# A change to a kernel

A Trainium2 kernel in Tile. Each change is traced through the code before it is run; then its result is given, and at the end why.

## The inputs

From the reference program:

~~~python
D_MODEL = 1024
BATCH = 1
SEQ = 512
DEPTH = 2
MLA_HEADS = 8
MLA_NOPE = 64
MLA_ROPE = 32
MLA_V = 64
Q_LORA = 384
KV_LORA = 256
ROPE_BASE = 10000.0
DSA_HEADS = 8
DSA_DIM = 64
IDX_HEADS = 8
IDX_DIM = 32
TOPK_MAX = 256
D_MIX = MLA_HEADS * MLA_V + DSA_HEADS * DSA_DIM
N_EXPERTS = 16
N_GROUPS = 4
EXPERTS_PER_GROUP = N_EXPERTS // N_GROUPS
TOP_K_EXPERTS = 2
GROUP_SCORE_K = 2
D_FF_EXPERT = 512
ALPHA = (2.0 * DEPTH) ** 0.25
BETA = (8.0 * DEPTH) ** -0.25
Q_BLOCK = 128
LN_EPS = 1e-5
RMS_EPS = 1e-6
SPLIT_SIZES = (Q_LORA, KV_LORA, MLA_ROPE, DSA_HEADS * DSA_DIM, DSA_DIM, DSA_DIM,
               IDX_HEADS * IDX_DIM, IDX_DIM, IDX_HEADS)
SPLIT_POINTS = tuple(int(v) for v in np.cumsum(SPLIT_SIZES)[:-1])
IN_COLS = int(sum(SPLIT_SIZES))
DSA_V_START = int(sum(SPLIT_SIZES[:5]))
kernel_name = 'hybrid_mla_dsa_grouped_moe_deepnorm'
_drawn_inputs = setup_inputs
def setup_inputs(seed: int = 0) -> dict:
    key = jax.random.key(seed)
    ks = jax.random.split(key, 20)
    f32 = jnp.float32
    nrm = lambda k, shape, s: jax.random.normal(k, shape, f32) * s
    col_scale = np.ones((IN_COLS,), np.float32)
    col_scale[DSA_V_START:DSA_V_START + DSA_DIM] = BETA
    w_in = nrm(ks[1], (DEPTH, D_MODEL, IN_COLS), D_MODEL ** -0.5) * jnp.asarray(col_scale)
    return {
        'x': jax.random.normal(ks[0], (BATCH, SEQ, D_MODEL), f32),
        'w_in': w_in,
        'q_norm_g': 1.0 + nrm(ks[2], (DEPTH, Q_LORA), 0.02),
        'w_q_up': nrm(ks[3], (DEPTH, Q_LORA, MLA_HEADS * (MLA_NOPE + MLA_ROPE)), Q_LORA ** -0.5),
        'kv_norm_g': 1.0 + nrm(ks[4], (DEPTH, KV_LORA), 0.02),
        'w_uk': nrm(ks[5], (DEPTH, KV_LORA, MLA_HEADS * MLA_NOPE), KV_LORA ** -0.5),
        'w_uv': nrm(ks[6], (DEPTH, KV_LORA, MLA_HEADS * MLA_V), BETA * KV_LORA ** -0.5),
        'w_o': nrm(ks[7], (DEPTH, D_MIX, D_MODEL), BETA * D_MIX ** -0.5),
        'ln1_g': 1.0 + nrm(ks[8], (DEPTH, D_MODEL), 0.02),
        'ln1_b': nrm(ks[9], (DEPTH, D_MODEL), 0.02),
        'router_w': nrm(ks[10], (D_MODEL, N_EXPERTS), D_MODEL ** -0.5),
        'router_bias': nrm(ks[11], (N_EXPERTS,), 0.01),
        'w_gate': nrm(ks[12], (DEPTH, N_EXPERTS, D_MODEL, D_FF_EXPERT), BETA * D_MODEL ** -0.5),
        'w_up': nrm(ks[13], (DEPTH, N_EXPERTS, D_MODEL, D_FF_EXPERT), BETA * D_MODEL ** -0.5),
        'w_down': nrm(ks[14], (DEPTH, N_EXPERTS, D_FF_EXPERT, D_MODEL), BETA * D_FF_EXPERT ** -0.5),
        'ln2_g': 1.0 + nrm(ks[15], (DEPTH, D_MODEL), 0.02),
        'ln2_b': nrm(ks[16], (DEPTH, D_MODEL), 0.02),
    }
def setup_inputs(seed=0):
    import zlib
    import numpy as np
    out = dict(_drawn_inputs(seed))
    spreads = {}
    factors = {'q_norm_g': 8.0, 'kv_norm_g': 8.0, 'router_bias': 3.895}
    for name, (base, spread) in spreads.items():
        noise = np.random.default_rng([zlib.crc32(name.encode()), seed]).standard_normal(out[name].shape)
        drawn = base * np.exp(spread * noise) if base else spread * noise
        out[name] = __import__('jax').numpy.asarray(drawn.astype(out[name].dtype))
    for name, factor in factors.items():
        out[name] = (out[name] * factor).astype(out[name].dtype)
    return out
~~~

## The kernel

This version passes the check below.

~~~python
import numpy as np
from contextlib import ExitStack
import concourse.bass as bass
import concourse.tile as tile
from concourse import mybir
from concourse._compat import with_exitstack
F32 = mybir.dt.float32
BF = mybir.dt.bfloat16
F16 = mybir.dt.float16
F32R = mybir.dt.float32r
I32 = mybir.dt.int32
AF = mybir.ActivationFunctionType
OP = mybir.AluOpType
AX = mybir.AxisListType
L, T, D = 2, 512, 1024
NT = T // 128
NE, FF = 16, 512
ALPHA = (2.0 * L) ** 0.25
CAP = 128
BIG = 1e30
NU4, NU5, NXG, NBIG, NHL = 10, 2, 2, 6, 4
POOL_EVERY = 4
LOWER = 1500
SC_MLA = 96.0 ** -0.5
SC_IDX = 32.0 ** -0.5
SC_IW = 8.0 ** -0.5
T_S, T_IQ, T_DKV, T_KVA, T_QA, T_DQ = 0, 1, 3, 4, 6, 9
N_COLT = 13
_C = {}
_off = 0
for _n, _w in (("id", 128), ("cte", 512), ("cto", 512), ("cm", 512), ("dist", 512),
               ("d0", 128), ("rik", 128), ("rkr", 128), ("rdk", 128), ("ones", 128),
               ("lt", 16), ("gw", 16), ("slot", 128), ("tok2", 4), ("slope", 8)):
    _C[_n] = (_off, _w)
    _off += _w
NCONST = _off
def make_rows():
    t = np.arange(128)[:, None] + 128 * np.arange(NT)[None, :] - 512
    return np.stack([t, 2 * t], axis=1)[..., None].repeat(NE, -1).reshape(128, 2 * NT * NE)
def make_consts():
    c = np.zeros((128, NCONST), np.float32)
    def put(name, a):
        o, w = _C[name]
        c[:, o:o + w] = a
    p = np.arange(128)[:, None]
    j = np.arange(128)[None, :]
    half = 16
    inv = (np.float32(10000.0) ** (-np.arange(half, dtype=np.float32) / np.float32(half))).astype(np.float32)
    ang = (np.arange(T, dtype=np.float32)[None, :] * inv[:, None]).astype(np.float32)
    cos = np.cos(ang).astype(np.float32)
    sin = np.sin(ang).astype(np.float32)
    cos2 = np.concatenate([cos, cos])
    sin2 = np.concatenate([-sin, sin])
    one = np.ones((64, T), np.float32)
    put("id", np.eye(128))
    put("cte", np.concatenate([one, cos2, sin2]))
    put("cto", np.concatenate([cos2, sin2, one]))
    base = p - (np.arange(512)[None, :] - 384)
    put("cm", np.where(base >= 0, 0.0, BIG))
    put("dist", base)
    put("d0", np.where(p >= j, p - j, 1e33))
    put("rik", p == (j % 32))
    put("rkr", (p == 64 + j % 32) | (p == 96 + j % 32))
    put("rdk", p == (j % 64))
    put("ones", 1.0)
    lt = (np.arange(4)[None, :] < np.arange(4)[:, None]).astype(np.float32)
    put("lt", np.broadcast_to(lt.reshape(1, 16), (128, 16)))
    put("gw", np.broadcast_to(np.tile(4.0 - np.arange(4), 4)[None], (128, 16)))
    put("slot", np.broadcast_to(np.arange(128)[None, :] + 1.0, (128, 128)))
    put("tok2", 2 * (p + 128 * np.arange(4)[None, :]))
    put("slope", np.broadcast_to(2.0 ** -(np.arange(8) + 1.0), (128, 8)))
    return c
@with_exitstack
def block_kernel(ctx, tc, xT0, x0, win, wqk, wuv, wo, gvec, lnp, rw, rb, wgu, wdn, consts, stripd, rowsd, out):
    nc = tc.nc
    PS = bass.MemoryType.PSUM
    cst = ctx.enter_context(tc.tile_pool(name="cst", bufs=1))
    big = ctx.enter_context(tc.tile_pool(name="big", bufs=NBIG))
    hlp = ctx.enter_context(tc.tile_pool(name="hlp", bufs=NHL))
    sl = ctx.enter_context(tc.tile_pool(name="sl", bufs=1))
    sm = ctx.enter_context(tc.tile_pool(name="sm", bufs=2))
    psp = ctx.enter_context(tc.tile_pool(name="psp", bufs=1, space=PS))
    drm = ctx.enter_context(tc.tile_pool(name="drm", bufs=1, space=bass.MemoryType.DRAM))
    cn = cst.tile([128, NCONST], F32, name="cn")
    strip = cst.tile([128, 512], BF, name="strip")
    gv = cst.tile([128, L, 21], F32, name="gv")
    rwt = cst.tile([128, 8, NE], F32, name="rwt")
    rbt = cst.tile([128, NE], F32, name="rbt")
    rv = cst.tile([128, 2, NT * NE], F16, name="rv")
    def C(name, a=0, b=None):
        o, w = _C[name]
        return cn[:, o + a:o + (w if b is None else b)]
    ident = C("id")
    def load_consts():
        nc.sync.dma_start(gv, gvec)
        nc.sync.dma_start(cn, consts)
        nc.sync.dma_start(strip, stripd)
        nc.sync.dma_start(rwt, rw)
        nc.sync.dma_start(rv.rearrange("p c m -> p (c m)"), rowsd)
        nc.sync.dma_start(rbt, bass.AP(tensor=rb.tensor, offset=rb.offset, ap=[[0, 128], [1, NE]]))
    XG = [cst.tile([128, D], F32, name=f"xg{i}") for i in range(NXG)]
    for t in XG:
        nc.gpsimd.memset(t, 0.0)
    def u4(name, dt=F32):
        return sl.tile([128, 1024], dt, name=name, tag="u4", bufs=NU4)
    def u4p(name, dt=F32):
        t = u4(name, dt)
        return t[:, :512], t[:, 512:]
    def u5(name):
        return sl.tile([128, 1280], F32, name=name, tag="u5", bufs=NU5)
    def ps(tag):
        return psp.tile([128, 512], F32, name=tag, bufs={"mm": 4, "tr": 2, "pv": 2}[tag])
    def bigt(dt=F32):
        return big.tile([128, 4096], dt, name="big")
    nlo = [0]
    def lo_part(lo, src, hi, sbuf):
        nlo[0] += 1
        e = nc.gpsimd if sbuf and nlo[0] % POOL_EVERY == 0 else nc.vector
        e.tensor_sub(lo, src, hi.bitcast(F32))
    def split(hi, lo, src, sbuf=False):
        nc.scalar.copy(hi, src)
        lo_part(lo, src, hi, sbuf)
    def granule(raw, g):
        t = hlp.tile([128, 2, 1024], F32R, name="hl")
        split(t[:, 0], t[:, 1], raw[:, g * 1024:(g + 1) * 1024], True)
        return t[:, 0], t[:, 1]
    def rsqrt(v, n, tag):
        h = sm.tile([128, n], I32, name=tag + "h")
        nc.vector.tensor_scalar(h, v.bitcast(I32), 1, None, op0=OP.logical_shift_right)
        z = sm.tile([128, n], F32, name=tag + "y")
        nc.vector.tensor_scalar(z.bitcast(I32), h, -1.0, float(0x5f3759df), op0=OP.mult, op1=OP.add)
        for it in range(3):
            a = sm.tile([128, n], F32, name=tag + "a")
            if n == 1:
                nc.vector.scalar_tensor_tensor(a, z, v, z, op0=OP.mult, op1=OP.mult)
            else:
                nc.vector.tensor_mul(a, z, z)
                nc.vector.tensor_mul(a, a, v)
            z2 = sm.tile([128, n], F32, name=tag + "y")
            if it < 2:
                nc.vector.scalar_tensor_tensor(z2, a, (3.0, 12.0)[it], z, op0=OP.subtract, op1=OP.mult)
            else:
                nc.vector.tensor_scalar(a, a, -1.0 / 8192, 3.0 / 32, op0=OP.mult, op1=OP.add)
                nc.vector.tensor_mul(z2, z, a)
            z = z2
        return z
    def layer_norm(z, s0, s1, g, b, out):
        nm = sm.tile([128, 1], F32, name="lnm")
        nc.vector.tensor_scalar(nm, s0, s1, -1.0 / D, op0=OP.add, op1=OP.mult)
        q = sm.tile([128, 1], F32, name="lnq")
        jk = u4("jk")
        nc.scalar.activation(jk, z, AF.Square, bias=nm, accum_out=q)
        nc.vector.scalar_tensor_tensor(out, z, nm, g, op0=OP.add, op1=OP.mult)
        v = sm.tile([128, 1], F32, name="lnv")
        nc.vector.tensor_scalar(v, q, 1.0 / D, 1e-5, op0=OP.mult, op1=OP.add)
        r = rsqrt(v, 1, "ln")
        nc.vector.scalar_tensor_tensor(out, out, r, b, op0=OP.mult, op1=OP.add)
        return nm, r
    def transpose4(src, c0):
        p = ps("tr")
        for k in range(4):
            nc.tensor.transpose(p[:, k * 128:(k + 1) * 128], src[:, c0 + k * 128:c0 + (k + 1) * 128], ident)
        return p
    def ln_params(l, i):
        r = []
        for k in (2 * i, 2 * i + 1):
            t = u4("lnp")
            a = lnp[l, k]
            nc.sync.dma_start(t, bass.AP(tensor=a.tensor, offset=a.offset, ap=[[0, 128], [1, D]]))
            r.append(t)
        return r
    xdr = [drm.tile([T, D], F32, name=f"xdr{l}") for l in range(L)]
    ydr = [drm.tile([2 * T, D], F32, name=f"ydr{l}") for l in range(L)]
    x1d = drm.tile([T, D], F32, name="x1d")
    def mm3(p, wh, wl, xh, xl, first, last):
        n = len(wh)
        for k in range(n):
            nc.tensor.matmul(p, wh[k], xh[k], start=(first and k == 0), stop=False)
            nc.tensor.matmul(p, wh[k], xl[k], start=False, stop=False)
        for k in range(n):
            nc.tensor.matmul(p, wl[k], xh[k], start=False, stop=(last and k == n - 1))
    def load_win(l, s, wraw):
        w = bigt()
        n = min(4, N_COLT - 4 * s) * 1024
        nc.sync.dma_start(w[:, :n], win[l, :, 4 * s * 1024:4 * s * 1024 + n])
        wraw[s] = w
    def attention(l, xh, xl, wraw, x_dram):
        xh = xh.rearrange("p (k t) -> p k t", k=8)
        xl = xl.rearrange("p (k t) -> p k t", k=8)
        def raw(s):
            if s not in wraw:
                load_win(l, s, wraw)
            return wraw[s]
        def proj(ct):
            th, tl = granule(raw(ct // 4), ct % 4)
            if ct + 2 < N_COLT:
                raw((ct + 2) // 4)
            wh = [th[:, k * 128:(k + 1) * 128] for k in range(8)]
            wl = [tl[:, k * 128:(k + 1) * 128] for k in range(8)]
            p = ps("mm")
            mm3(p, wh, wl, [xh[:, k, :] for k in range(8)], [xl[:, k, :] for k in range(8)], True, True)
            return p
        ke, ko = u4p("ke")
        p = proj(T_S)
        S, SR = u4p("S")
        nc.scalar.copy(S, p)
        nc.vector.tensor_mul(SR[64:128], p[64:128], C("cte")[64:128])
        iq = u4p("iq")
        for i in range(2):
            p = proj(T_IQ + i)
            nc.scalar.copy(iq[i], p)
        p = proj(T_DKV)
        dkv, sq2 = u4p("dkv")
        nc.scalar.copy(dkv, p)
        ik4, dk2 = u4p("kk")
        p = ps("mm")
        nc.tensor.matmul(p, C("rik"), S, start=True, stop=True)
        nc.scalar.copy(ik4, p)
        p = ps("mm")
        nc.tensor.matmul(p, C("rkr")[64:128], SR[64:128], start=True, stop=True)
        nc.scalar.copy(ke[64:128], p[64:128])
        nc.scalar.copy(ko[0:64], p[0:64])
        p = ps("mm")
        nc.tensor.matmul(p, C("rdk"), dkv, start=True, stop=True)
        nc.scalar.copy(dk2, p)
        dvt = sm.tile([128, NT, 64], F32, name="dvt", bufs=1)
        iwt = sm.tile([128, NT, 8], F32, name="iwt", bufs=1)
        p = transpose4(dkv, 0)
        nc.scalar.copy(dvt, p.rearrange("p (a b) -> p a b", a=NT)[:, :, 64:128])
        p = transpose4(S, 0)
        nc.scalar.activation(iwt, p.rearrange("p (a b) -> p a b", a=NT)[:, :, 32:40], AF.Copy, scale=SC_IW)
        DDt = u4("dd")
        DD3 = sm.tile([128, 128], F32, name="dd3", bufs=1)
        DD = [[C("d0")], [DDt[:, 0:256]], [DDt[:, 256:640]], [DDt[:, 640:1024], DD3]]
        for i in range(1, NT):
            n = 128 * (i + 1)
            acc, work = u4p("aw")
            rel = None
            for h in range(8):
                p = ps("mm")
                b = 32 * (h % 4)
                nc.tensor.matmul(p[:, :n], iq[h // 4][b:b + 32, i * 128:(i + 1) * 128], ik4[b:b + 32, :n],
                                 start=True, stop=True)
                if h % 2 == 0:
                    rel = u4p("rel")
                r = rel[h % 2]
                nc.scalar.activation(r[:, :n], p[:, :n], AF.Relu, scale=SC_IDX)
                w = iwt[:, i, h:h + 1]
                if h == 0:
                    nc.vector.scalar_tensor_tensor(acc[:, :n], r[:, :n], w, C("cm", 384 - 128 * i),
                                                   op0=OP.mult, op1=OP.subtract)
                else:
                    nc.vector.scalar_tensor_tensor(acc[:, :n], r[:, :n], w, acc[:, :n],
                                                   op0=OP.mult, op1=OP.add)
            keep = tc.cur_priority
            tc.cur_priority = keep + LOWER
            src = acc
            for _ in range(16):
                m8 = sm.tile([128, 8], F32, name="m8")
                nc.vector.max(m8, src[:, :n])
                nc.vector.match_replace(work[:, :n], m8, src[:, :n], -3e38)
                src = work
            nc.vector.tensor_tensor(work[:, :n], work[:, :n], acc[:, :n], op=OP.is_equal)
            o = 0
            for dd in DD[i]:
                w = dd.shape[1]
                nc.vector.scalar_tensor_tensor(dd, work[:, o:o + w], 1e33,
                                               C("dist", 384 - 128 * i + o, 384 - 128 * i + o + w),
                                               op0=OP.mult, op1=OP.add)
                o += w
            tc.cur_priority = keep
        kvg = u4p("kvg")
        sqk = u4p("sqk")
        for i in range(2):
            p = proj(T_KVA + i)
            nc.scalar.activation(kvg[i], p, AF.Copy, scale=gv[:, l, 3 + i:4 + i])
            nc.scalar.activation(sqk[i], p, AF.Square)
        nc.gpsimd.tensor_add(sqk[0], sqk[0], sqk[1])
        qg01 = u4p("qg01")
        qg2, dgt = u4p("qg2")
        qg = [qg01[0], qg01[1], qg2]
        sqq = list(u4p("sqq")) + [sq2]
        for i in range(3):
            p = proj(T_QA + i)
            nc.scalar.activation(qg[i], p, AF.Copy, scale=gv[:, l, i:i + 1])
            nc.scalar.activation(sqq[i], p, AF.Square)
            if i:
                nc.gpsimd.tensor_add(sqq[0], sqq[0], sqq[i])
        p = ps("pv")
        for j, q in enumerate((sqk[0], sqq[0])):
            for t in range(NT):
                nc.tensor.matmul(p[:, j * 4 + t:j * 4 + t + 1], q[:, t * 128:(t + 1) * 128], C("ones", 0, 1),
                                 start=True, stop=True)
        ms = sm.tile([128, 8], F32, name="ms")
        nc.vector.tensor_scalar(ms[:, 0:4], p[:, 0:4], 1.0 / 256, 1e-6, op0=OP.mult, op1=OP.add)
        nc.vector.tensor_scalar(ms[:, 4:8], p[:, 4:8], 1.0 / 384, 1e-6, op0=OP.mult, op1=OP.add)
        rs = rsqrt(ms, 8, "rms")
        bc = []
        for j, f in ((0, 1.0), (1, -SC_MLA)):
            p = ps("pv")
            for t in range(NT):
                dg = dgt[:, t * 128:(t + 1) * 128]
                nc.vector.tensor_scalar(dg, ident, rs[:, j * 4 + t:j * 4 + t + 1], f, op0=OP.mult, op1=OP.mult)
                nc.tensor.matmul(p[:, t * 128:(t + 1) * 128], C("ones"), dg, start=True, stop=True)
            bc.append(p)
        ckv = kvg
        for i in range(2):
            nc.vector.tensor_mul(ckv[i], kvg[i], bc[0])
        cte, cto = u4p("ct")
        nc.vector.tensor_mul(cte, C("cte"), bc[1])
        nc.vector.tensor_mul(cto, C("cto"), bc[1])
        wq = bigt()
        nc.sync.dma_start(wq, wqk[l])
        wqu = wq[:, :3072].rearrange("p (h k m) -> p h k m", h=8, k=3)
        wuk = wq[:, 3072:].rearrange("p (k m) -> p k m", k=2)
        wv = u4("wv").rearrange("p (k m) -> p k m", k=2)
        nc.sync.dma_start(wv, wuv[l])
        dqV = bigt().rearrange("p (a b) -> p a b", a=8)
        for i in range(4):
            p = proj(T_DQ + i)
            nc.scalar.activation(dqV[:, i, :], p, AF.Copy, scale=-0.125)
        for t in range(NT):
            p = ps("mm")
            for k in range(2):
                nc.tensor.matmul(p, ckv[k][:, t * 128:(t + 1) * 128], wv[:, k, :], start=(k == 0), stop=(k == 1))
            nc.scalar.copy(dqV[:, 4 + t, :], p)
        ch, cl = bigt(F32R), bigt(F32R)
        ptb = bigt()
        npt = [0]
        PTO = [0, 512, 896, 1152]
        PO = [0, 128, 384, 768]
        def softmax_T(score, mask):
            o = (npt[0] % 3) * 1280
            npt[0] += 1
            pt = ptb[:, o:o + 1280]
            mn = sm.tile([128, NT], F32, name="mn")
            su = sm.tile([128, NT], F32, name="su")
            P = u5("P")
            for i in range(NT):
                n = 128 * (i + 1)
                p = ps("mm")
                score(p[:, :n], i, n)
                e = P[:, PO[i]:PO[i] + n]
                nc.vector.tensor_tensor_reduce(out=e, in0=p[:, :n], in1=mask(i, n), scale=1.0, scalar=3e38,
                                               op0=OP.add, op1=OP.min, accum_out=mn[:, i:i + 1])
                nc.scalar.activation(e, e, AF.Exp, bias=mn[:, i:i + 1], scale=-1.0, accum_out=su[:, i:i + 1])
            rc = sm.tile([128, NT], F32, name="rc")
            nc.vector.reciprocal(rc, su)
            for i in range(NT):
                n = 128 * (i + 1)
                e = P[:, PO[i]:PO[i] + n]
                nc.vector.tensor_scalar(e, e, rc[:, i:i + 1], None, op0=OP.mult)
            for kb in range(NT):
                p = ps("tr")
                for i in range(kb, NT):
                    nc.tensor.transpose(p[:, (i - kb) * 128:(i - kb + 1) * 128],
                                        P[:, PO[i] + kb * 128:PO[i] + (kb + 1) * 128], ident)
                w = 512 - 128 * kb
                nc.scalar.copy(pt[:, PTO[kb]:PTO[kb] + w], p[:, :w])
            return pt
        def pv(pts, val, j):
            p = ps("pv")
            for kb in range(NT):
                for s in range(2):
                    nc.tensor.matmul(p[s * 64:(s + 1) * 64, kb * 128:], val(s, kb),
                                     pts[s][:, PTO[kb]:PTO[kb] + 512 - 128 * kb],
                                     start=(kb == 0), stop=(kb == NT - 1), skip_group_check=True)
            split(ch[:, j * 512:(j + 1) * 512], cl[:, j * 512:(j + 1) * 512], p)
        for hp in range(4):
            p = ps("mm")
            for k in range(2):
                nc.tensor.matmul(p, wuk[:, k, hp * 128:(hp + 1) * 128], ckv[k], start=(k == 0), stop=(k == 1))
            nc.scalar.copy(ke[0:64], p[0:64])
            nc.scalar.copy(ko[64:128], p[64:128])
            pts = []
            q2 = u4p("q")
            for s in range(2):
                h = 2 * hp + s
                p = ps("mm")
                for k in range(3):
                    nc.tensor.matmul(p, wqu[:, h, k, :], qg[k], start=(k == 0), stop=(k == 2))
                q = q2[s]
                nc.vector.tensor_mul(q, p, cto if s else cte)
                kk = ko if s else ke
                def score(o, i, n):
                    nc.tensor.matmul(o, q[:, i * 128:(i + 1) * 128], kk[:, :n], start=True, stop=True)
                pts.append(softmax_T(score, lambda i, n: C("cm", 384 - 128 * i)))
            pv(pts, lambda s, kb: dqV[:, 4 + kb, (2 * hp + s) * 64:(2 * hp + s + 1) * 64], hp)
        for hp in range(4):
            pts = []
            for s in range(2):
                h = 2 * hp + s
                b = 64 * s
                def score(o, i, n):
                    nc.tensor.matmul(o, dqV[b:b + 64, hp, i * 128:(i + 1) * 128], dk2[b:b + 64, :n],
                                     start=True, stop=True)
                mt = {}
                def mask(i, n):
                    if i % 2 == 0:
                        mt[0] = u4("mh")
                    o = 0 if i % 2 == 0 else 128 * i
                    m = mt[0][:, o:o + n]
                    c = 0
                    for dd in DD[i]:
                        w = dd.shape[1]
                        nc.gpsimd.tensor_tensor(m[:, c:c + w], dd, C("slope", h, h + 1).to_broadcast([128, w]),
                                                op=OP.mult)
                        c += w
                    return m
                pts.append(softmax_T(score, mask))
            pv(pts, lambda s, kb: dvt[:, kb, :], 4 + hp)
        ch = ch.rearrange("p (k t) -> p k t", k=8)
        cl = cl.rearrange("p (k t) -> p k t", k=8)
        wos = []
        for i in range(2):
            w = bigt()
            nc.sync.dma_start(w, wo[l, i])
            if i == 0:
                wos += [granule(w, j) for j in range(4)]
            else:
                for a in range(2):
                    t = bigt(F32R)
                    for b in range(2):
                        th, tl = (t[:, (2 * b + c) * 1024:(2 * b + c + 1) * 1024] for c in range(2))
                        split(th, tl, w[:, (2 * a + b) * 1024:(2 * a + b + 1) * 1024], True)
                        wos.append((th, tl))
        g, b = ln_params(l, 0)
        wgb = sm.tile([128, 8, 2, NE], F32, name="wgb", bufs=1)
        for j in range(2):
            nc.gpsimd.tensor_tensor(wgb[:, :, j, :], rwt,
                                    gv[:, l, 5 + 8 * j:13 + 8 * j][:, :, None].to_broadcast([128, 8, NE]), op=OP.mult)
        p = ps("pv")
        for k in range(8):
            nc.tensor.matmul(p[:, :2 * NE], C("ones"), wgb[:, k], start=(k == 0), stop=(k == 7))
        c01 = sm.tile([128, 2 * NE], F32, name="c01", bufs=1)
        nc.scalar.copy(c01, p[:, :2 * NE])
        pre = {("gu", 0): load_gu(l, 0)}
        R = route_tiles()
        lg = sm.tile([128, NT * NE], F32, name="lg", bufs=1)
        for t in range(NT):
            lastt = t == NT - 1
            z = u4("z")
            nc.sync.dma_start(z, x_dram[t * 128:(t + 1) * 128, :])
            ss = sm.tile([128, 2], F32, name="lns")
            pp = [ps("mm"), ps("mm")]
            for ii in ((0,), (1,)) if lastt else ((0, 1),):
                for k in range(8):
                    wh, wl = wos[k]
                    xa, xb = (x[:, k, t * 128:(t + 1) * 128] for x in (ch, cl))
                    for x, w, first, last in ((xa, wh, k == 0, False), (xa, wl, False, False), (xb, wh, False, k == 7)):
                        for i in ii:
                            nc.tensor.matmul(pp[i], x, w[:, i * 512:(i + 1) * 512], start=first, stop=last)
            if lastt:
                pre["gu", 1] = load_gu(l, 1)
            xt = u4p("xt")
            pl = ps("pv")
            for i in range(2):
                zi = z[:, i * 512:(i + 1) * 512]
                nc.vector.scalar_tensor_tensor(zi, zi, ALPHA, pp[i], op0=OP.mult, op1=OP.add,
                                               accum_out=ss[:, i:i + 1])
            x1 = u4("x1")
            nm, rs = layer_norm(z, ss[:, 0:1], ss[:, 1:2], g, b, x1)
            st = (nc.sync if t >= 2 else nc.scalar).dma_start(xdr[l][t * 128:(t + 1) * 128, :], x1)
            for i in range(2):
                nc.scalar.copy(xt[i], transpose4(z, 512 * i))
                for k in range(4 * i, 4 * i + 4):
                    nc.tensor.matmul(pl[:, :NE], xt[i][:, (k % 4) * 128:(k % 4 + 1) * 128], wgb[:, k, 0, :],
                                     start=(k == 0), stop=(k == 7))
            lt = lg[:, t * NE:(t + 1) * NE]
            nc.vector.scalar_tensor_tensor(lt, c01[:, :NE], nm, pl[:, :NE], op0=OP.mult, op1=OP.add)
            nc.vector.scalar_tensor_tensor(lt, lt, rs, c01[:, NE:], op0=OP.mult, op1=OP.add)
            if t == NT - 2:
                route(R, lg, 0, NT - 1)
        with tc.issue_after(st.ins):
            pre["wd", 0] = load_wd(l, 0)
            pre["gu", 2] = load_gu(l, 2)
        route(R, lg, NT - 1, NT)
        return R, pre
    def load_gu(l, e):
        ws = []
        for k in range(2):
            w = bigt()
            nc.sync.dma_start(w, wgu[l, e, :, 4096 * k:4096 * (k + 1)])
            ws.append(w)
        return ws
    def load_wd(l, e):
        w = bigt()
        nc.sync.dma_start(w, wdn[l, e])
        return w
    def route_tiles():
        W = NT * NE
        R = {n: sm.tile([128, W], F32, name="r_" + n, bufs=1) for n in ("pos", "a2", "gm")}
        R["sel"] = sm.tile([128, W], BF, name="r_sel", bufs=1)
        R["gates"] = sm.tile([128, 2 * NT], F32, name="r_gates", bufs=1)
        R["cmi"] = sm.tile([128, 1], I32, name="r_cmi", bufs=1)
        R["rv"] = sm.tile([128, NT * NE], F16, name="r_rv", bufs=1)
        R["scr"] = u4("route")
        R["o"] = 0
        return R
    def route(R, lg, ta, tb):
        n = tb - ta
        W = n * NE
        cs = slice(ta * NE, tb * NE)
        def st(m=W):
            t = R["scr"][:, R["o"]:R["o"] + m]
            R["o"] += m
            return t
        def tok(t):
            return t.rearrange("p (t e) -> p t e", t=n)
        def v4(t):
            return t.rearrange("p (g a b) -> p g a b", a=4, b=4)
        def v16(t):
            return t.rearrange("p (g a) -> p g a", a=16)
        G = 4 * n
        gm = R["gm"][:, cs]
        sel = R["sel"][:, cs]
        bia = st()
        nc.scalar.activation(gm, lg[:, cs], AF.Tanh, scale=0.5)
        nc.vector.tensor_scalar(gm, gm, 0.5, 0.5, op0=OP.mult, op1=OP.add)
        nc.vector.tensor_add(tok(bia), tok(gm), rbt[:, None, :].to_broadcast([128, n, NE]))
        b4 = bia.rearrange("p (g j) -> p g j", j=4)
        pr = st(G * 6).rearrange("p (g j) -> p g j", j=6)
        nc.vector.tensor_add(pr[:, :, 0:3], b4[:, :, 0:3], b4[:, :, 1:4])
        nc.vector.tensor_add(pr[:, :, 3:5], b4[:, :, 0:2], b4[:, :, 2:4])
        nc.vector.tensor_add(pr[:, :, 5:6], b4[:, :, 0:1], b4[:, :, 3:4])
        gs = st(G)
        nc.vector.reduce_max(gs, pr, axis=AX.X)
        gs4 = gs.rearrange("p (t g) -> p t g", t=n)
        mx = st(n)
        nc.vector.reduce_max(mx, gs4, axis=AX.X)
        ge = st(G)
        ge4 = ge.rearrange("p (t g) -> p t g", t=n)
        nc.vector.tensor_tensor(ge4, gs4, mx[:, :, None].to_broadcast([128, n, 4]), op=OP.is_equal)
        nc.vector.tensor_mul(ge, ge, C("gw", 0, G))
        nc.vector.reduce_max(mx, ge4, axis=AX.X)
        nc.vector.tensor_tensor(ge4, ge4, mx[:, :, None].to_broadcast([128, n, 4]), op=OP.is_equal)
        t1, t2 = st(4 * W), st(4 * W)
        lt = C("lt")[:, None, :].to_broadcast([128, G, 16])
        bj = b4[:, :, :, None].to_broadcast([128, G, 4, 4])
        bi = b4[:, :, None, :].to_broadcast([128, G, 4, 4])
        nc.vector.tensor_tensor(v4(t1), bi, bj, op=OP.is_ge)
        nc.vector.tensor_tensor(v4(t2), bi, bj, op=OP.is_gt)
        nc.vector.tensor_mul(v16(t1), v16(t1), lt)
        nc.vector.tensor_max(t1, t1, t2)
        rk = st()
        nc.vector.reduce_sum(rk, t1.rearrange("p (a b) -> p a b", b=4), axis=AX.X)
        nc.vector.scalar_tensor_tensor(sel.rearrange("p (g j) -> p g j", j=4), rk.rearrange("p (g j) -> p g j", j=4),
                                       1.5, ge[:, :, None].to_broadcast([128, G, 4]), op0=OP.is_lt, op1=OP.mult)
        pc = ps("pv")
        for t in range(ta, tb):
            o = (t - ta) * NE
            for u in range(t + 1):
                nc.tensor.matmul(pc[:, o:o + NE], strip[:, 128:256] if u < t else strip[:, 0:128],
                                 R["sel"][:, u * NE:(u + 1) * NE], start=(u == 0), stop=(u == t))
        nc.vector.tensor_mul(R["pos"][:, cs], pc[:, :W], sel)
        R["t1"] = t1
    def route_rest(R):
        W = NT * NE
        sel, gm, a2 = R["sel"], R["gm"], R["a2"]
        scr = u4("route2")
        t1, ws = scr[:, :4 * W], scr[:, 4 * W:4 * W + NT]
        def tok(t):
            return t.rearrange("p (t e) -> p t e", t=NT)
        lt = C("lt")[:, None, :].to_broadcast([128, 16, 16])
        s4 = sel.rearrange("p (g j) -> p g j", j=4)
        nc.vector.tensor_tensor(t1.rearrange("p (g a b) -> p g a b", a=4, b=4),
                                s4[:, :, None, :].to_broadcast([128, 16, 4, 4]),
                                s4[:, :, :, None].to_broadcast([128, 16, 4, 4]), op=OP.mult)
        t16 = t1.rearrange("p (g a) -> p g a", a=16)
        nc.vector.tensor_mul(t16, t16, lt)
        nc.vector.reduce_sum(a2, t1.rearrange("p (a b) -> p a b", b=4), axis=AX.X)
        nc.vector.tensor_add(R["rv"], rv[:, 1], a2)
        cmx = scr[:, 4 * W + NT:4 * W + NT + 1]
        nc.vector.reduce_max(cmx, R["pos"], axis=AX.X)
        pm = ps("tr")
        nc.tensor.transpose(pm[0:1, 0:128], cmx, ident)
        cm1 = scr[:, 4 * W + NT + 1:4 * W + NT + 2]
        nc.vector.reduce_max(cm1[0:1], pm[0:1, 0:128], axis=AX.X)
        nc.vector.tensor_copy(R["cmi"][0:1], cm1[0:1])
        nc.vector.tensor_mul(gm, gm, sel)
        nc.vector.reduce_sum(ws, tok(gm), axis=AX.X)
        nc.vector.reciprocal(ws, ws)
        nc.vector.scalar_tensor_tensor(tok(gm), tok(gm), 0.5, ws[:, :, None].to_broadcast([128, NT, NE]),
                                       op0=OP.mult, op1=OP.mult)
        t2 = scr[:, 5 * W:6 * W]
        nc.vector.tensor_mul(t1[:, :W], gm, a2)
        nc.vector.reduce_sum(R["gates"][:, NT:], tok(t1[:, :W]), axis=AX.X)
        nc.vector.tensor_sub(t2, gm, t1[:, :W])
        nc.vector.reduce_sum(R["gates"][:, :NT], tok(t2), axis=AX.X)
    def silu_mul(h, pg, pu):
        nc.scalar.activation(h, pg, AF.Tanh, scale=0.5)
        nc.vector.scalar_tensor_tensor(h, h, 1.0, pg, op0=OP.add, op1=OP.mult)
        nc.vector.tensor_mul(h, h, pu)
    def ffn_plain(l, e, xg):
        def piece(w, k):
            t = u4("wp")
            nc.sync.dma_start(t, w[l, bass.ds(e, 1), :, k * 1024:(k + 1) * 1024].rearrange("o p m -> p (o m)"))
            return t
        xt = u4p("xt")
        for i in range(2):
            nc.scalar.copy(xt[i], transpose4(xg, 512 * i))
        pg, pu = ps("mm"), ps("mm")
        for k in range(8):
            lhs = xt[k // 4][:, (k % 4) * 128:(k % 4 + 1) * 128]
            w = piece(wgu, k)
            nc.tensor.matmul(pg, lhs, w[:, :FF], start=(k == 0), stop=(k == 7))
            nc.tensor.matmul(pu, lhs, w[:, FF:], start=(k == 0), stop=(k == 7))
        h, hT = u4p("h")
        silu_mul(h, pg, pu)
        nc.scalar.copy(hT, transpose4(h, 0))
        py = [ps("pv"), ps("pv")]
        for k in range(4):
            w = piece(wdn, k)
            for i in range(2):
                nc.tensor.matmul(py[i], hT[:, k * 128:(k + 1) * 128], w[:, i * 512:(i + 1) * 512],
                                 start=(k == 0), stop=(k == 3))
        for i in range(2):
            nc.scalar.copy(xg[:, i * 512:(i + 1) * 512], py[i])
    def experts(l, r, pre):
        scat = []
        st = {}
        def fetch(e):
            oh = sm.tile([128, NT, 128], F16, name="oh")
            pos = r["pos"].rearrange("p (t e) -> p t e", t=NT)[:, :, e:e + 1]
            nc.vector.tensor_tensor(oh, C("slot")[:, None, :].to_broadcast([128, NT, 128]),
                                    pos.to_broadcast([128, NT, 128]), op=OP.is_equal)
            ii = sm.tile([128, 2], I32, name="ii", bufs=4)
            xg = XG[e % NXG]
            st[e] = dict(xg=xg, ii=ii, oh=oh)
            index(e, 0)
            nc.gpsimd.indirect_dma_start(out=xg, out_offset=None, in_=xdr[l],
                                         in_offset=bass.IndirectOffsetOnAxis(ap=ii[:, 0:1], axis=0),
                                         bounds_check=T - 1, oob_is_err=False)
        def index(e, j):
            p = ps("pv")
            for t in range(NT):
                m = (r["rv"] if j else rv[:, 0])[:, t * NE + e:t * NE + e + 1]
                nc.tensor.matmul(p[:, 0:1], st[e]["oh"][:, t, :], m, start=(t == 0), stop=(t == NT - 1))
            nc.vector.tensor_scalar(st[e]["ii"][:, j:j + 1], p[:, 0:1], (512.0, 1024.0)[j], None, op0=OP.add)
        def rows_T(e, i):
            if i == 0:
                st[e]["x"] = u4("xh", F32R), u4("xl", F32R)
            xh, xl = st[e]["x"]
            p = transpose4(st[e]["xg"], 512 * i)
            split(xh[:, i * 512:(i + 1) * 512], xl[:, i * 512:(i + 1) * 512], p)
        def gate_up(e, between):
            xh, xl = st[e]["x"]
            pg, pu = ps("mm"), ps("mm")
            for k in range(8):
                if k in between:
                    between[k]()
                wh, wl = granule(pre["gu", e][k // 4], k % 4)
                a, b = xh[:, k * 128:(k + 1) * 128], xl[:, k * 128:(k + 1) * 128]
                for x, w, last in ((a, wh, False), (b, wh, False), (a, wl, k == 7)):
                    nc.tensor.matmul(pg, x, w[:, :512], start=(k == 0 and x is a and w is wh), stop=last)
                    nc.tensor.matmul(pu, x, w[:, 512:], start=(k == 0 and x is a and w is wh), stop=last)
            h = u4("h")[:, :512]
            silu_mul(h, pg, pu)
            st[e]["h"] = h
        def h_T(e):
            p = transpose4(st[e]["h"], 0)
            hh, hl = u4p("hT", F32R)
            split(hh, hl, p)
            st[e]["hT"] = (hh, hl)
        def down(e):
            hh, hl = st[e]["hT"]
            py = [ps("pv"), ps("pv")]
            for k in range(4):
                wh, wl = granule(pre["wd", e], k)
                a, b = hh[:, k * 128:(k + 1) * 128], hl[:, k * 128:(k + 1) * 128]
                for x, w, last in ((a, wh, False), (b, wh, False), (a, wl, k == 3)):
                    for i in range(2):
                        nc.tensor.matmul(py[i], x, w[:, i * 512:(i + 1) * 512],
                                         start=(k == 0 and x is a and w is wh), stop=last)
            y = u4("y")
            for i in range(2):
                nc.scalar.copy(y[:, i * 512:(i + 1) * 512], py[i])
            s = nc.gpsimd.indirect_dma_start(out=ydr[l], in_=y, in_offset=None,
                                             out_offset=bass.IndirectOffsetOnAxis(ap=st[e]["ii"][:, 1:2], axis=0),
                                             bounds_check=2 * T - 1, oob_is_err=False)
            for o in scat:
                tc.declare_no_dep(s.ins, o.ins, reason="rows of other tokens")
            scat.append(s)
        fetch(0)
        fetch(1)
        route_rest(r)
        index(0, 1)
        index(1, 1)
        overflow(l, r)
        rows_T(0, 0)
        rows_T(0, 1)
        for e in range(NE):
            between = {}
            if e:
                between[2] = lambda: h_T(e - 1)
            if e + 1 < NE:
                between[5] = lambda: rows_T(e + 1, 0)
                between[6] = lambda: rows_T(e + 1, 1)
            if e + 2 < NE:
                between[7] = lambda: (fetch(e + 2), index(e + 2, 1))
            gate_up(e, between)
            if e:
                down(e - 1)
            if e + 1 < NE and ("wd", e + 1) not in pre:
                pre["wd", e + 1] = load_wd(l, e + 1)
            if e + 3 < NE:
                pre["gu", e + 3] = load_gu(l, e + 3)
        gb = ln_params(l, 1)
        wraw = {}
        if l + 1 < L:
            for i in range(2):
                load_win(l + 1, i, wraw)
        h_T(NE - 1)
        down(NE - 1)
        return gb, wraw
    def overflow(l, r):
        cnt = nc.values_load(r["cmi"][0:1, 0:1], min_val=0, max_val=T,
                             skip_runtime_bounds_check_because="a count of at most T tokens")
        od = drm.tile([NE, 128, NT], F32, name=f"od{l}")
        with tc.If(cnt > CAP):
            W = NT * NE
            scr = u4("oscr")
            ov, de = scr[:, :W], scr[:, W:2 * W]
            om = scr[:, 2 * W:3 * W].rearrange("p (e m) -> p e m", e=NE)
            nc.vector.tensor_scalar(ov, r["pos"], float(CAP) + 0.5, None, op0=OP.is_gt)
            d3 = de.rearrange("p (t e) -> p t e", t=NT)
            nc.vector.tensor_add(d3, r["a2"].rearrange("p (t e) -> p t e", t=NT),
                                 C("tok2")[:, :, None].to_broadcast([128, NT, NE]))
            nc.vector.tensor_scalar(de, de, -4096.0, None, op0=OP.add)
            nc.vector.tensor_mul(de, de, ov)
            nc.vector.tensor_scalar(de, de, 4096.0, None, op0=OP.add)
            nc.vector.tensor_copy(om, de.rearrange("p (t e) -> p e t", t=NT))
            nc.sync.dma_start(od.rearrange("e p m -> p e m"), om)
            with tc.For_i(0, NE, 1) as e:
                oe = sm.tile([128, NT], F32, name="o_oe", bufs=1)
                nc.sync.dma_start(oe, od[bass.ds(e, 1)].rearrange("o p m -> p (o m)"))
                oi = sm.tile([128, NT], I32, name="o_oi", bufs=1)
                nc.vector.tensor_copy(oi, oe)
                for t in range(NT):
                    xr = u4("xr")
                    nc.sync.dma_start(xr, xdr[l][t * 128:(t + 1) * 128, :])
                    ffn_plain(l, e, xr)
                    nc.gpsimd.indirect_dma_start(out=ydr[l],
                                                 out_offset=bass.IndirectOffsetOnAxis(ap=oi[:, t:t + 1], axis=0),
                                                 in_=xr, in_offset=None, bounds_check=2 * T - 1, oob_is_err=False)
    def combine(l, r, g, b):
        last = l == L - 1
        xh, xl = (None, None) if last else (bigt(F32R), bigt(F32R))
        ga = r["gates"]
        ys, xs = [], []
        for t in range(NT):
            xr = u4("xr")
            nc.sync.dma_start(xr, xdr[l][t * 128:(t + 1) * 128, :])
            xs.append(xr)
        for t in range(NT):
            if t % 2 == 0:
                yt = bigt()
            y = yt[:, (t % 2) * 2048:(t % 2 + 1) * 2048]
            nc.sync.dma_start(y, ydr[l][2 * t * 128:2 * (t + 1) * 128, :].rearrange("(p a) d -> p (a d)", a=2))
            ys.append(y)
        for t in range(NT):
            z, y0, y1 = xs[t], ys[t][:, :D], ys[t][:, D:]
            g0, g1 = ga[:, t:t + 1], ga[:, NT + t:NT + t + 1]
            nc.scalar.mul(z, z, ALPHA)
            if t == 0:
                nc.vector.scalar_tensor_tensor(z, y0, g0, z, op0=OP.mult, op1=OP.add)
            else:
                nc.scalar.activation(y0, y0, AF.Copy, scale=g0)
                nc.gpsimd.tensor_add(z, z, y0)
            ss = sm.tile([128, 1], F32, name="cs")
            nc.vector.scalar_tensor_tensor(z, y1, g1, z, op0=OP.mult, op1=OP.add, accum_out=ss)
            layer_norm(z, ss, 0.0, g, b, z)
            if last:
                nc.scalar.dma_start(out[t * 128:(t + 1) * 128, :], z)
            else:
                nc.scalar.dma_start(x1d[t * 128:(t + 1) * 128, :], z)
                for i in range(2):
                    p = transpose4(z, 512 * i).rearrange("p (a b) -> p a b", a=4)
                    c = (slice(None), slice(4 * i, 4 * i + 4), slice(t * 128, (t + 1) * 128))
                    split(xh.rearrange("p (k t) -> p k t", k=8)[c], xl.rearrange("p (k t) -> p k t", k=8)[c], p)
        return xh, xl
    xf, xh, xl = bigt(), bigt(F32R), bigt(F32R)
    w0 = bigt()
    for i in range(4):
        c = slice(i * 1024, (i + 1) * 1024)
        nc.sync.dma_start(xf[:, c], xT0[:, c])
        nc.sync.dma_start(w0[:, c], win[0, :, c])
        split(xh[:, c], xl[:, c], xf[:, c], True)
    load_consts()
    src = x0
    wraw = {0: w0}
    for l in range(L):
        r, pre = attention(l, xh, xl, wraw, src)
        (g, b), wraw = experts(l, r, pre)
        xh, xl = combine(l, r, g, b)
        src = x1d
def layouts(a):
    c = np.ascontiguousarray
    x = a["x"].reshape(T, D)
    w = a["w_in"]
    qa, kva, kr, dq, dk, dv, iq, ik, iw = np.split(w, np.cumsum([384, 256, 32, 512, 64, 64, 256, 32]), axis=2)
    sw = np.concatenate([kr[:, :, 16:], kr[:, :, :16]], axis=2)
    pad = np.zeros((L, D, 24), w.dtype)
    cols = np.concatenate([ik, iw, pad, kr, sw, iq, dk, dv, kva, qa, dq], axis=2)
    win = c(cols.reshape(L, 8, 128, N_COLT, 128).transpose(0, 2, 3, 1, 4)).reshape(L, 128, N_COLT * 1024)
    q = a["w_q_up"].reshape(L, 384, 8, 96)
    heads = []
    for h in range(8):
        nope, rope = q[:, :, h, :64], q[:, :, h, 64:]
        swap = np.concatenate([rope[..., 16:], rope[..., :16]], axis=2)
        heads.append(np.concatenate([rope, swap, nope] if h % 2 else [nope, rope, swap], axis=2))
    wqu = np.stack(heads, axis=2).reshape(L, 3, 128, 8, 128).transpose(0, 2, 3, 1, 4).reshape(L, 128, 3072)
    wuk = a["w_uk"].reshape(L, 2, 128, 512).transpose(0, 2, 1, 3).reshape(L, 128, 1024)
    gv = np.concatenate([a["q_norm_g"].reshape(L, 3, 128), a["kv_norm_g"].reshape(L, 2, 128),
                         a["ln1_g"].reshape(L, 8, 128), a["ln1_b"].reshape(L, 8, 128)], axis=1)
    lnp = np.stack([a["ln1_g"], a["ln1_b"], a["ln2_g"], a["ln2_b"]], axis=1)
    gu = np.concatenate([a["w_gate"].reshape(L, NE, 8, 128, FF), a["w_up"].reshape(L, NE, 8, 128, FF)], axis=4)
    return {
        "xT0": c(x.T.reshape(8, 128, T).transpose(1, 0, 2)).reshape(128, 8 * T),
        "x0": c(x),
        "win": win,
        "wqk": c(np.concatenate([wqu, wuk], axis=2)),
        "wuv": c(a["w_uv"].reshape(L, 2, 128, 512).transpose(0, 2, 1, 3)),
        "wo": c(a["w_o"].reshape(L, 2, 4, 128, D).transpose(0, 1, 3, 2, 4)).reshape(L, 2, 128, 4096),
        "gvec": c(gv.transpose(2, 0, 1)),
        "lnp": c(lnp),
        "rw": c(a["router_w"].reshape(8, 128, NE).transpose(1, 0, 2)),
        "rb": c(a["router_bias"].reshape(1, NE)),
        "wgu": c(gu.transpose(0, 1, 3, 2, 4)).reshape(L, NE, 128, 8 * 1024),
        "wdn": c(a["w_down"].reshape(L, NE, 4, 128, D).transpose(0, 1, 3, 2, 4)).reshape(L, NE, 128, 4096),
        "consts": make_consts(),
        "stripd": (np.arange(512)[None, :] >= np.arange(128)[:, None]).astype(mybir.dt.np(BF)),
        "rowsd": make_rows().astype(mybir.dt.np(F16)),
    }
def kernel(**inputs):
    import concourse.bacc as bacc
    from concourse.bass_utils import run_bass_kernel_spmd
    nc = bacc.Bacc("TRN2", target_bir_lowering=False, num_devices=1)
    arrays = layouts({k: np.asarray(v) for k, v in inputs.items()})
    args = [nc.dram_tensor(n, v.shape, mybir.dt.from_np(v.dtype), kind="ExternalInput").ap()
            for n, v in arrays.items()]
    args.append(nc.dram_tensor("out_0_dram", (1, T, D), F32, kind="ExternalOutput").ap()
                .rearrange("b t d -> (b t) d"))
    with tile.TileContext(nc) as tc:
        block_kernel(tc, *args)
    r = run_bass_kernel_spmd(nc, [arrays], core_ids=[0])
    return r.results[0]["out_0_dram"]
~~~

## The check

Each version is built for the chip and then run in the instruction-level simulator with its race detector on. The run must end, and the outputs must be finite and agree with the reference within bounds. A version can fail by a data race, a semaphore race, a deadlock, NaN or inf, wrong values, a read of memory that it has not written, or a refusal by the build. The simulator fills memory that was never written with NaN and refuses most reads of bytes that still belong to an earlier tile. Tile gives a tile its slot at its first write; tiles of one tag take their slots in the order in which the code first writes them, while other ready work may be reordered; a deadlock over slots is found when the kernel is built. The race detector takes semaphore waits and drains, with what follows from them, as order. Queue order serves between TensorE's matmuls and transposes, except in the row-tile case below; on another engine it does not order a compute instruction's write after an earlier compute instruction's read, whatever the distance. It also counts as data races, when nothing orders them, two engines on one PSUM bank and 32-partition quadrant, reads included; two matmuls from different row tiles of one tiling mode into one bank and quadrant; and two Pool instructions in which different Q7 cores both read or both write the same 16 partitions, the cores being counted from each operand's start partition. A wait on an engine's compute instruction covers its earlier compute instructions. Most reads of SBUF or PSUM bytes last written under another tensor's name are refused, padding included.

## Change 1, to the kernel above

~~~diff
--- before.py
+++ after.py
@@ -18,7 +18,7 @@
 ALPHA = (2.0 * L) ** 0.25
 CAP = 128
 BIG = 1e30
-NU4, NU5, NXG, NBIG, NHL = 10, 2, 2, 6, 4
+NU4, NU5, NBIG, NHL = 12, 2, 6, 4
 POOL_EVERY = 4
 LOWER = 1500
 SC_MLA = 96.0 ** -0.5
@@ -98,9 +98,6 @@
         nc.sync.dma_start(rwt, rw)
         nc.sync.dma_start(rv.rearrange("p c m -> p (c m)"), rowsd)
         nc.sync.dma_start(rbt, bass.AP(tensor=rb.tensor, offset=rb.offset, ap=[[0, 128], [1, NE]]))
-    XG = [cst.tile([128, D], F32, name=f"xg{i}") for i in range(NXG)]
-    for t in XG:
-        nc.gpsimd.memset(t, 0.0)
     def u4(name, dt=F32):
         return sl.tile([128, 1024], dt, name=name, tag="u4", bufs=NU4)
     def u4p(name, dt=F32):
@@ -161,13 +158,15 @@
         for k in range(4):
             nc.tensor.transpose(p[:, k * 128:(k + 1) * 128], src[:, c0 + k * 128:c0 + (k + 1) * 128], ident)
         return p
+    last_load, last_mask = [None], [None]
     def ln_params(l, i):
         r = []
-        for k in (2 * i, 2 * i + 1):
-            t = u4("lnp")
-            a = lnp[l, k]
-            nc.sync.dma_start(t, bass.AP(tensor=a.tensor, offset=a.offset, ap=[[0, 128], [1, D]]))
-            r.append(t)
+        with tc.issue_after(last_load[0]):
+            for k in (2 * i, 2 * i + 1):
+                t = u4("lnp")
+                a = lnp[l, k]
+                nc.sync.dma_start(t, bass.AP(tensor=a.tensor, offset=a.offset, ap=[[0, 128], [1, D]]))
+                r.append(t)
         return r
     xdr = [drm.tile([T, D], F32, name=f"xdr{l}") for l in range(L)]
     ydr = [drm.tile([2 * T, D], F32, name=f"ydr{l}") for l in range(L)]
@@ -182,7 +181,7 @@
     def load_win(l, s, wraw):
         w = bigt()
         n = min(4, N_COLT - 4 * s) * 1024
-        nc.sync.dma_start(w[:, :n], win[l, :, 4 * s * 1024:4 * s * 1024 + n])
+        last_load[0] = nc.sync.dma_start(w[:, :n], win[l, :, 4 * s * 1024:4 * s * 1024 + n]).ins
         wraw[s] = w
     def attention(l, xh, xl, wraw, x_dram):
         xh = xh.rearrange("p (k t) -> p k t", k=8)
@@ -275,7 +274,7 @@
             p = proj(T_KVA + i)
             nc.scalar.activation(kvg[i], p, AF.Copy, scale=gv[:, l, 3 + i:4 + i])
             nc.scalar.activation(sqk[i], p, AF.Square)
-        nc.gpsimd.tensor_add(sqk[0], sqk[0], sqk[1])
+        anchor = nc.gpsimd.tensor_add(sqk[0], sqk[0], sqk[1]).ins
         qg01 = u4p("qg01")
         qg2, dgt = u4p("qg2")
         qg = [qg01[0], qg01[1], qg2]
@@ -310,11 +309,12 @@
         nc.vector.tensor_mul(cte, C("cte"), bc[1])
         nc.vector.tensor_mul(cto, C("cto"), bc[1])
         wq = bigt()
-        nc.sync.dma_start(wq, wqk[l])
+        last_load[0] = nc.sync.dma_start(wq, wqk[l]).ins
         wqu = wq[:, :3072].rearrange("p (h k m) -> p h k m", h=8, k=3)
         wuk = wq[:, 3072:].rearrange("p (k m) -> p k m", k=2)
         wv = u4("wv").rearrange("p (k m) -> p k m", k=2)
-        nc.sync.dma_start(wv, wuv[l])
+        with tc.issue_after(last_load[0]):
+            nc.sync.dma_start(wv, wuv[l])
         dqV = bigt().rearrange("p (a b) -> p a b", a=8)
         for i in range(4):
             p = proj(T_DQ + i)
@@ -403,8 +403,10 @@
                     c = 0
                     for dd in DD[i]:
                         w = dd.shape[1]
-                        nc.gpsimd.tensor_tensor(m[:, c:c + w], dd, C("slope", h, h + 1).to_broadcast([128, w]),
-                                                op=OP.mult)
+                        with tc.issue_after(anchor):
+                            last_mask[0] = nc.gpsimd.tensor_tensor(m[:, c:c + w], dd,
+                                                                   C("slope", h, h + 1).to_broadcast([128, w]),
+                                                                   op=OP.mult)
                         c += w
                     return m
                 pts.append(softmax_T(score, mask))
@@ -414,7 +416,7 @@
         wos = []
         for i in range(2):
             w = bigt()
-            nc.sync.dma_start(w, wo[l, i])
+            last_load[0] = nc.sync.dma_start(w, wo[l, i]).ins
             if i == 0:
                 wos += [granule(w, j) for j in range(4)]
             else:
@@ -427,6 +429,7 @@
         g, b = ln_params(l, 0)
         wgb = sm.tile([128, 8, 2, NE], F32, name="wgb", bufs=1)
         for j in range(2):
+          with tc.issue_after(anchor):
             nc.gpsimd.tensor_tensor(wgb[:, :, j, :], rwt,
                                     gv[:, l, 5 + 8 * j:13 + 8 * j][:, :, None].to_broadcast([128, 8, NE]), op=OP.mult)
         p = ps("pv")
@@ -452,6 +455,7 @@
                             nc.tensor.matmul(pp[i], x, w[:, i * 512:(i + 1) * 512], start=first, stop=last)
             if lastt:
                 pre["gu", 1] = load_gu(l, 1)
+                pre["xg"] = xg_tile(), xg_tile()
             xt = u4p("xt")
             pl = ps("pv")
             for i in range(2):
@@ -476,6 +480,11 @@
             pre["gu", 2] = load_gu(l, 2)
         route(R, lg, NT - 1, NT)
         return R, pre
+    def xg_tile():
+        t = u4("xg")
+        with tc.issue_after(last_mask[0].ins):
+            nc.gpsimd.memset(t, 0.0)
+        return t
     def load_gu(l, e):
         ws = []
         for k in range(2):
@@ -485,7 +494,7 @@
         return ws
     def load_wd(l, e):
         w = bigt()
-        nc.sync.dma_start(w, wdn[l, e])
+        last_load[0] = nc.sync.dma_start(w, wdn[l, e]).ins
         return w
     def route_tiles():
         W = NT * NE
@@ -625,7 +634,7 @@
             nc.vector.tensor_tensor(oh, C("slot")[:, None, :].to_broadcast([128, NT, 128]),
                                     pos.to_broadcast([128, NT, 128]), op=OP.is_equal)
             ii = sm.tile([128, 2], I32, name="ii", bufs=4)
-            xg = XG[e % NXG]
+            xg = pre["xg"][e % 2]
             st[e] = dict(xg=xg, ii=ii, oh=oh)
             index(e, 0)
             nc.gpsimd.indirect_dma_start(out=xg, out_offset=None, in_=xdr[l],
@@ -750,7 +759,8 @@
         ys, xs = [], []
         for t in range(NT):
             xr = u4("xr")
-            nc.sync.dma_start(xr, xdr[l][t * 128:(t + 1) * 128, :])
+            with tc.issue_after(last_load[0]):
+                nc.sync.dma_start(xr, xdr[l][t * 128:(t + 1) * 128, :])
             xs.append(xr)
         for t in range(NT):
             if t % 2 == 0:
~~~

### Trace

1. Hunks in order.
- `NU4` goes from 10 to 12 and `NXG` goes away.
- The two `cst` tiles `XG` and their start-of-kernel memsets are removed.
- `last_load` and `last_mask` are new lists, and `ln_params` loads go under `issue_after(last_load[0])`.
- `load_win`, the `wqk` load, the `wo` loads and `load_wd` record `.ins`.
- `anchor` names the Pool add on `sqk`.
- The `wv` load is ordered after the `wqk` load.
- Mask multiplies are ordered after `anchor`, and the last one is kept in `last_mask`. The `wgb` multiplies are ordered after `anchor`.
- At `lastt`, two `xg_tile()` calls take u4 tiles with Pool memsets, ordered after the last mask.
- `fetch` uses `pre["xg"][e % 2]`.
- `combine` orders its `xr` loads after `last_load`.

2. Space. Removed: 2 × 1024 × 4 = 8192 bytes per partition. Added: two u4 slots of 4096 bytes, also 8192. Growth is zero.

3. Names. `NXG` and `XG` were read only in the removed lines and in `fetch`, which is changed. `xg_tile` is a closure defined before `attention` is called at the bottom. `pre` reaches `fetch` as an argument of `experts`. The key "xg" does not clash with the test `("wd", e + 1) not in pre`. The two-space `with` in the `wgb` loop sits at column 10 and its body at 12, so it parses.

4. Are the anchors ever None, or of the wrong kind? `last_load` holds `.ins` objects. Its first reader is the `wv` load, just after the `wqk` assignment. `last_mask` holds the returned instruction, and `xg_tile` takes `.ins` from it, after all eight DSA heads have set it. `anchor` is already `.ins`. All match the form `tc.issue_after(st.ins)`. The engines match too: sync anchors for sync loads, Pool anchors for Pool work.

5. Are the xg bytes written under their own name before the first read? The gather for e=0 leaves rows whose index is 512 (sum 0 plus 512.0, above `bounds_check=T - 1`) untouched. `rows_T` then reads all 128 rows. `nc.gpsimd.memset(t, 0.0)` covers [128, 1024] in full, once per layer, on the same tile object. For e=2 the untouched rows hold expert 0's rows or zeros, both finite. The scatter indices of such rows come from `ii[:, 1]` = 1024, above 2T-1 = 1023, so they are dropped. No NaN gets in by this way.

6. Is memset before gather ordered, and gather before the next reads? Both write one tracked tile, so Tile emits the wait for write after write. In trip e, `between[7]` issues `fetch(e+2)`, which writes xg[e%2]. Its last readers are the transposes of `rows_T(e)`, traced in trip e-1. For e=13, `fetch(15)` writes xg[1], read by `rows_T(13)` in trip 12, and `rows_T(15)` comes in trip 14. All are tile accesses in code order, as they must be for tracking.

7. Does the slot under xg carry another owner's pending access? Its former tenants (masks, q, z, jk and so on) are released only after all accessors, and the memset is the first write that takes the slot. Pool masks and the memset both start at partition 0, so one Q7 core serves the same 16 partitions in both. No cross-core pair appears.

8. Slots at the end of attention. With 12 slots, trip t=3 can hold lnp ×2, the `route` scratch, z(3), xg ×2, jk, x1 and xt: nine. Older tiles of t=2 can remain, but their remaining readers (transposes, xdr store, logit matmuls) need no later u4 tile. The memset of xg precedes jk(3), x1(3) and xt(3) in first-write order. It waits for a slot, for its turn in first-write order and for the last mask, which precedes the context matmuls. No cycle.

9. Slots in the experts. xg0 and xg1 are held from there to `rows_T(14)` and `rows_T(15)`, leaving 10 for the rest, the old count. In a middle trip e=7 the rest are xh/xl of 7, xh/xl of 8, h(6), hT(6), h(7) and y(6): eight. Inside the `If` the body needs oscr, xr, wp pieces, xt and h, again within 10, and xg is only held across it. After `rows_T(15)` no accessor of xg remains, so the lnp tiles at the end do not wait for anything behind them.

10. Can the new sync edges form a cycle with the big slots?
- wqk: xh, xl, slab 2 and wq precede dqV and slab 3. In layer 0 wq waits only on xf, slab 0 or slab 1, whose readers need no wv.
- lnp in attention follows the load of `wo[l, 1]`. That load needs a slot, such as that of wq, dqV or ptb, freed by the heads. The heads use u4 tiles that come before lnp in order, so lnp is never needed by them.
- lnp at the end of `experts` follows wd15, loaded in trip 14. wd15 needs a slot from gu/wd tiles of earlier experts, whose consumers `gate_up` and `down` up to 14 use earlier u4 tiles.
- `combine` for l=0: xr follows `load_win(1, 1)`. At most gu15 ×2, wd14, wd15, win0 and win1 are live, which is six, so win1 does not wait for an xr. For l=1 the anchor is wd15 again.

11. Could the Pool edges cycle? `anchor` needs the KVA projections, which use no mask and no `wgb`. Masks need DD, made by low-priority Vector work that depends only on indexer scores. `work` and `acc` tiles come earlier in u4 order than sqk, so delaying DD can hold their slots, but nothing in that Vector work waits on the anchor. `wgb` has `bufs=1`; layer 1's write waits for layer 0's logit matmuls, long past.

12. Do the edges remove a needed wait? `issue_after` only adds NoSync order; data waits are still derived from accesses. The xr loads of xdr and the ydr reads keep their dependences, and `declare_no_dep` among the scatters is untouched. No PSUM tile or semaphore changes.

13. Weighing. No fault stood. The riskiest new access is the partial gather into a recycled u4 slot. It is closed by the full `nc.gpsimd.memset(t, 0.0)` in each layer, with the slot balance of 12 less 2 held. The remaining doubt is a slot deadlock at build; the counts speak against it. The forecast is a pass.

Verdict before the run: it passes the check (chance of passing: 82 in 100).

### Result

The version deadlocked.

~~~text
DeadlockException: Deadlock detected!
Tile hl_2795 (needed by I-2796, InstTensorCopy from kernel.py::118) is waiting for a slot of tag 'hl' (without tag= or offset=, a tile's tag is its name) of pool 'hlp' (bufs=4); all of that tag's slots are held by hl_2759, hl_2768, hl_2777, hl_2786.
Tile oh_3134 (needed by I-3135, InstTensorTensor from kernel.py::634) is waiting for a slot of tag 'oh' (without tag= or offset=, a tile's tag is its name) of pool 'sm' (bufs=2); all of that tag's slots are held by oh_2838, oh_2964.
Tile oscr_2389 (needed by I-2388, BassTileConditionalBlock from kernel.py::729) is waiting for a slot of tag 'u4' of pool 'sl' (bufs=12); only 2 of that tag's slots are held (by xg_2238, xg_2240), but this control-flow block can't start until as many are free as its body uses.
Tile big_2869 (needed by I-2870, InstDMACopy from kernel.py::497) is waiting for a slot of tag 'big' (without tag= or offset=, a tile's tag is its name) of pool 'big' (bufs=6); all of that tag's slots are held by big_1823, big_2234, big_2236, big_2296, big_2298, big_2300.
If the tiles on a line above must be live at the same time, raise bufs= for their tag or give some of them another tag.
  line 854, in kernel: with tile.TileContext(nc) as tc:
~~~

## Trying a fix

The u4 line of the message is the root. Tag u4 has 12 slots, and only `xg_2238` and `xg_2240` are held, yet the block whose first tile is `oscr_2389` cannot start. Ten slots are free, so its body claims more than ten: its loop cycles through `xr`, `xt`, `wp` and `h` tiles and likely spreads over all 12. Change 1 set this off with `pre["xg"] = xg_tile(), xg_tile()` before `overflow(l, r)`. The xg readers, `rows_T`, stand after the block and first write `tr` and u4 tiles, as its body does, so by first-write order neither side can move. The `hl` and `big` lines follow from expert 0 waiting for `rows_T`. With the body and `NU4` as they are, a repair must leave no u4 tile live across `tc.If`. Creating and gathering xg after `overflow` does that and keeps the shared slots; a larger `NU4` could let the body claim more.

~~~diff
--- before.py
+++ after.py
@@ -456,5 +456,4 @@
             if lastt:
                 pre["gu", 1] = load_gu(l, 1)
-                pre["xg"] = xg_tile(), xg_tile()
             xt = u4p("xt")
             pl = ps("pv")
@@ -691,10 +690,11 @@
                 tc.declare_no_dep(s.ins, o.ins, reason="rows of other tokens")
             scat.append(s)
+        route_rest(r)
+        overflow(l, r)
+        pre["xg"] = xg_tile(), xg_tile()
         fetch(0)
         fetch(1)
-        route_rest(r)
         index(0, 1)
         index(1, 1)
-        overflow(l, r)
         rows_T(0, 0)
         rows_T(0, 1)
~~~

Before the block, the u4 tiles of attention and `route_rest` have no readers left behind it, so all 12 slots can come free. The xg tiles are then first written after `oscr` and hold two slots, leaving ten for the experts, as before the change. Space is unchanged, and full memsets still precede the partial gathers. The new risks are the `last_mask` edge crossing the block and a later slot wait that the first deadlock hid. Both look small. Chance of passing: 83 in 100.

The patched version passed the check.

The run confirms that the build finds slots once no xg tile spans the block, and the simulated run passes; the patched version was not run on a chip. The patch cures the fault. It places the first two gathers behind `route_rest` and the block; before the change the code issued them ahead of both. The edges at `wgb` and elsewhere were not tested alone.

## Why change 1 failed

The rule that decides the case is in the refusal: a conditional block starts only when as many slots of a tag are free as its body uses, and `tc.If` is scheduled as one unit. A tile of that tag that is written before the block and read after it, by a reader that cannot move ahead of the block, lowers the number that can ever be free. Before the change `XG` sat in pool `cst`, so all `NU4` = 10 slots of u4 could be free at the block.

On a chip. The build stops while the instructions are being ordered, so no program exists and nothing reaches a chip.

The trace in hindsight. Step 9 went wrong: "Inside the `If` the body needs oscr, xr, wp pieces, xt and h, again within 10, and xg is only held across it." It let 10 remaining slots suffice without counting. The printed body creates `oscr` and then, for each of four t, xr, xt, eight wp, h and four more wp: 15 tiles, so 61 in all, against `bufs=NU4` = 12. A body that cycles through the tag can take all of it. The exact count that the block reserves is not printed, but the span of xg across the block is. The patched version removes that span and leaves `NU4` at 12.

Step 13 named a slot deadlock as the remaining doubt but rested on "the counts speak against it", which is step 9's error.

To carry over. When a tile moves into a pool tag that a conditional block also uses, check whether it is written before the block and last read after it by a reader that cannot move ahead of the block, and subtract each such tile from the slots that can be free when the block starts. The tiles that the body creates, Python loops unrolled, need not all fit at once: the same 61 tiles were built with 10 slots before the change and with 12 in the patched version. But a body that creates at least as many tiles as the tag has slots may claim every slot, and its count of tiles live at one time does not show that fewer will do.
